# A change to a kernel

A Trainium2 kernel in Tile. Each change is traced through the code before it is run; then its result is given, and at the end why.

## The inputs

From the reference program:

~~~python
D_MODEL = 1024
BATCH = 1
SEQ = 512
DEPTH = 1
MIX_WIDTH = D_MODEL
SSM_WIDTH = MIX_WIDTH // 2
ATTN_WIDTH = MIX_WIDTH - SSM_WIDTH
SSM_GROUP = 16
SSM_GROUPS = SSM_WIDTH // SSM_GROUP
SSM_STATE = 64
HEAD_DIM = 64
N_HEADS = ATTN_WIDTH // HEAD_DIM
IDX_HEADS = 8
IDX_DIM = 64
TOPK_MAX = 256
QBLOCK = 32
NUM_BUCKETS = 32
MAX_DISTANCE = 128
EPS = 1e-6
DT_MIN = 1e-3
DT_MAX = 1e-1
SPLITS = (SSM_WIDTH, SSM_WIDTH, ATTN_WIDTH, ATTN_WIDTH, ATTN_WIDTH, ATTN_WIDTH,
          IDX_HEADS * IDX_DIM, IDX_DIM, IDX_HEADS)
IN_WIDTH = 2 * SSM_WIDTH + 4 * ATTN_WIDTH + IDX_HEADS * IDX_DIM + IDX_DIM + IDX_HEADS
POOL_WINDOWS = (2, 4, 8, 16)
N_POOL_GROUPS = len(POOL_WINDOWS)
POOL_GROUP = D_MODEL // 8
POOL_WIDTH = POOL_GROUP * N_POOL_GROUPS
N_HEADS_2 = D_MODEL // HEAD_DIM
N_KV_GROUPS = 2
HEADS_PER_GROUP = N_HEADS_2 // N_KV_GROUPS
ATTN_WIDTH_2 = N_HEADS_2 * HEAD_DIM
N_NSA_BRANCHES = 3
KV_WIDTH = N_NSA_BRANCHES * 2 * N_KV_GROUPS * HEAD_DIM
CMP_BLOCK = 32
def setup_inputs(seed=0):
    out = dict(first_inputs(seed))
    for name, value in second_inputs(seed + 1).items():
        if name != "x":
            out[name + "_2"] = value
    return out
def setup_inputs(seed=0):
    import zlib
    import numpy as np
    out = dict(_drawn_inputs(seed))
    spreads = {}
    factors = {'rel_bias': 4.714,
     'norm_g': 7.694,
     'b_ada': 8.0,
     'q_gain': 8.0,
     'k_gain': 8.0,
     'a_re': 64.0,
     'a_im': 64.0,
     'log_dt': 64.0,
     'b_re': 64.0,
     'b_im': 64.0,
     'c_re': 64.0,
     'c_im': 64.0,
     'w_glu': 3.007,
     'b_glu': 64.0,
     'q_norm_w_2': 38.002,
     'k_norm_w_2': 42.723,
     'cmp_b1_2': 64.0,
     'conv_b_2': 33.856,
     'attn_norm_w_2': 4.286,
     'pool_scale_2': 8.0,
     'cmp_pos_2': 5.92,
     'cmp_w1_2': 3.41,
     'ffn_norm_w_2': 8.0}
    for name, (base, spread) in spreads.items():
        noise = np.random.default_rng([zlib.crc32(name.encode()), seed]).standard_normal(out[name].shape)
        drawn = base * np.exp(spread * noise) if base else spread * noise
        out[name] = __import__('jax').numpy.asarray(drawn.astype(out[name].dtype))
    for name, factor in factors.items():
        out[name] = (out[name] * factor).astype(out[name].dtype)
    return out
~~~

## The kernel

This version passes the check below. Parts that the changes do not touch are left out, as marked.

~~~python
import math
from contextlib import ExitStack
import numpy as np
import concourse.bass as bass
import concourse.tile as tile
from concourse import mybir
F32 = mybir.dt.float32
F32R = mybir.dt.float32r
I32 = mybir.dt.int32
AF = mybir.ActivationFunctionType
OP = mybir.AluOpType
AX = mybir.AxisListType
PSUM = bass.MemoryType.PSUM
DRAM = bass.MemoryType.DRAM
S = 512
D = 1024
NT = 4
EPS = 1e-6
NEG = -1e30
DFF = 2752
NCMP = 31
OFF = (0, 128, 384, 768)
MIX = np.arange(512).reshape(2, 8, 2, 16).transpose(0, 2, 3, 1).reshape(-1)
def shape_constants():
    f = np.float32
    c = {}
    eye = np.eye(128, dtype=f)
    causal = np.zeros((128, 512), f)
    causal[:, 384:] = np.where(np.arange(128)[None, :] > np.arange(128)[:, None], NEG, 0.0)
    c["consts"] = np.concatenate([eye, eye[::-1], causal[:, 384:]], 1)
    r = np.arange(256, 640)
    dist = np.maximum(511 - r, 0)
    large = 16 + (np.log(np.maximum(dist, 1).astype(f) / f(16)) / f(math.log(8.0)) * f(16)).astype(np.int32)
    bucket = np.where(dist < 16, dist, np.minimum(large, 31))
    c["onehot"] = (bucket[None, :] == np.arange(32)[:, None]).astype(f)
    freqs = (f(10000.0) ** (-np.arange(32, dtype=f) / f(32))).astype(f)
    ang = (np.arange(S, dtype=f)[:, None] * freqs[None, :]).astype(f)
    tok = lambda a: a.reshape(NT, 128, -1).transpose(1, 0, 2).reshape(128, -1)
    c["rope"] = np.concatenate([tok(np.cos(ang)), tok(np.sin(ang))], 1).astype(f)
    t = np.arange(16)
    fix = np.zeros((4, 16), f)
    for g, w in enumerate((2, 4, 8, 16)):
        fix[g] = w / np.minimum(t + 1, w)
    q = np.arange(S)[:, None]
    end = np.arange(32)[None, :] * 16 + 31
    ok = (end <= q) & (np.arange(32)[None, :] < NCMP)
    c["att"] = np.concatenate([causal, tok(np.where(ok, 0.0, NEG)), tok(ok), np.tile(fix.reshape(1, 64), (128, 1))], 1).astype(f)
    return c
VECS = (("c", 8), ("norm_g", 8), ("b_ada", 24), ("attn_norm", 8), ("ffn_norm", 8), ("b_glu", 4), ("pool_scale", 4),
        ("cmp_b1", 2), ("gains", 2), ("lam", 48), ("cmp_pos", 32), ("conv", 172))
def layout(inputs):
    a = {k: np.asarray(v) for k, v in inputs.items()}
    f = a["x"].dtype
    col = lambda v: v.reshape(-1, 128).T
    pairs = lambda v: v[0].reshape((16, 2) + v.shape[2:])
    v = {"c": col(a["c"]), "norm_g": col(a["norm_g"]), "b_ada": col(a["b_ada"]), "attn_norm": col(a["attn_norm_w_2"]),
         "ffn_norm": col(a["ffn_norm_w_2"]), "b_glu": col(a["b_glu"][0][MIX]), "pool_scale": col(a["pool_scale_2"]),
         "cmp_b1": col(a["cmp_b1_2"]),
         "gains": np.stack([np.concatenate([a[n][0]] * 2) for n in ("q_gain", "k_gain")], 1)}
    states = [pairs(a[n]).transpose(1, 2, 0).reshape(128, 16) for n in ("a_re", "a_im")]
    v["lam"] = np.concatenate(states + [np.repeat(pairs(a["log_dt"]).T, 64, axis=0)], 1)
    v["cmp_pos"] = np.concatenate([p.reshape(16, 128).T for p in a["cmp_pos_2"][0]], 1)
    taps = []
    for w in (a["conv_w_2"][0, 0], a["conv_w_2"][0, 1], a["conv_w_2"][0, 2], a["conv_b_2"][0]):
        g, u = w[:DFF], w[DFF:]
        rows = np.concatenate([g[:2688], g[2688:], u[2688:], u[:2688]]).reshape(43, 128)
        taps.append(rows.T)
# ... lines 68 to 75 stand in the diff
           "far_bias": row(a["rel_bias"][31]),
           "head_norm": row(np.concatenate([a["q_norm_w_2"], a["k_norm_w_2"][0]], 0)),
           "cmp_w2": np.concatenate([w for w in a["cmp_w2_2"][0] for _ in range(2)], 1)}
    for n in ("w_ada", "w_in", "w_glu", "w_out", "w_in_2", "cmp_w1_2", "w_pool_br_2", "w_attn_br_2", "w_o_2", "w_up_2", "w_down_2"):
        out[n] = a[n][0]
    out["w_ada"] = out["w_ada"].T
    cols = np.arange(out["w_in"].shape[1])
    cols[:512] = np.arange(512).reshape(4, 8, 16).transpose(0, 2, 1).reshape(-1)
    cols[512:1024] = 512 + MIX
    out["w_in"] = out["w_in"][:, cols]
    out["w_glu"] = out["w_glu"][MIX][:, MIX]
    out["w_out"] = np.concatenate([out["w_out"][MIX], out["w_out"][512:]], 0)
    out["c_row"] = row(a["c"])
    out["pool_w_2"] = a["pool_w_2"][0].reshape(512, 128)
    return {k: np.ascontiguousarray(x) for k, x in {**out, **shape_constants()}.items()}
class Kern:
    def __init__(self, ctx, tc, A, out, dbg=None):
        self.ctx, self.tc, self.nc, self.A, self.out = ctx, tc, tc.nc, A, out
        self.dbg = dbg
    def dump(self, name, ap):
        if self.dbg is not None and name in self.dbg:
            if isinstance(ap, list):
                d = self.dbg[name]
                if len(d.shape) == 3 and d.shape[2] == 1024:
                    d = d.rearrange("p t (c n) -> p (t c) n", c=2)
                for k, t in enumerate(ap):
                    self.nc.gpsimd.dma_start(d[:, k, :] if len(d.shape) == 3 else d, (t.bitcast(F32) if t.dtype == F32R else t)[:, :d.shape[-1]])
                return
            if ap.dtype == F32R:
                ap = ap.bitcast(F32)
            self.nc.gpsimd.dma_start(self.dbg[name], ap)
    def pool(self, name, **kw):
        g = self.tc.tile_pool(name=name, bufs=kw.pop("bufs", 1), **kw)
        return g
    def pg(self, name, dt=F32, shape=None):
        return self.pp.tile(shape or [128, 512], dt, name=name, tag="pg", bufs=self.npages)
    def two(self, name):
        v = self.pg(name).rearrange("p (x a c) -> p x a c", x=2, c=16)
        return [v[:, 0], v[:, 1]]
    def pages(self, name, n, dt=F32):
        return [self.pg(name, dt) for _ in range(n)]
    def ps(self, shape=(128, 512), tag="g"):
        return self.psum.tile(list(shape), F32, name="ps_" + tag, tag=tag, bufs=self.psbufs[tag])
    def split(self, src, hi, lo, scale=None, eng=None):
        nc = self.nc
        if scale is None:
            nc.scalar.copy(hi, src)
            (eng or nc.vector).tensor_tensor(out=lo, in0=src, in1=hi, op=OP.subtract)
        else:
            nc.scalar.activation(hi, src, AF.Copy, scale=scale)
            nc.vector.scalar_tensor_tensor(out=lo, in0=src, scalar=scale, in1=hi, op0=OP.mult, op1=OP.subtract)
    def mm3(self, out, l, r, start, stop):
        mm = self.nc.tensor.matmul
        mm(out, lhsT=l[0], rhs=r[0], start=start, stop=False)
        mm(out, lhsT=l[0], rhs=r[1], start=False, stop=False)
        mm(out, lhsT=l[1], rhs=r[0], start=False, stop=stop)
    def wchunk(self, pieces, kt, last=128):
        nc = self.nc
        n = sum(s.shape[1] for s in pieces)
        per = 1024 // n
        out = []
        for k0 in range(0, kt, per):
            nk = min(per, kt - k0)
            tail = last != 128 and k0 + nk == kt
            raw, hi, lo = (self.wp.tile([128, 1024], d, name=t, tag=t, bufs=self.wbufs[t])[:, :nk * n].rearrange("p (k n) -> p k n", n=n)
                           for t, d in (("wraw", F32), ("whi", F32R), ("wlo", F32R)))
            c0 = 0
            for s in pieces:
                w = s.shape[1]
                nf = nk - 1 if tail else nk
                if nf:
                    nc.sync.dma_start(raw[:, :nf, c0:c0 + w], s[k0 * 128:(k0 + nf) * 128].rearrange("(k p) n -> p k n", p=128))
                if tail:
                    nc.sync.dma_start(raw[:last, nf, c0:c0 + w], s[(k0 + nf) * 128:(k0 + nf) * 128 + last])
                c0 += w
            if nf:
                self.split(raw[:, :nf], hi[:, :nf], lo[:, :nf], eng=self.weight_lo)
            if tail:
                self.split(raw[:last, nf], hi[:last, nf], lo[:last, nf])
            out += [(hi[:last if tail and k == nf else 128, k], lo[:last if tail and k == nf else 128, k]) for k in range(nk)]
# ... lines 156 to 296 left out
    def pv_steps(self, P, n, heads, unit):
# ... lines 298 to 302 left out
        def transposed(b, js):
# ... lines 304 to 312 left out
            else:
                nc.scalar.copy(t, pt[:, :w])
# ... lines 315 to 338 left out
    def run(self, stop=None):
# ... lines 340 to 349 left out
        self.pp = ctx.enter_context(self.pool("pages"))
# ... lines 351 to 377 left out
    def block1(self):
        nc, A, tc = self.nc, self.A, self.tc
        sm = self.sm
        TT, TS, STT = nc.vector.tensor_tensor, nc.vector.tensor_scalar, nc.vector.scalar_tensor_tensor
        PTT = nc.gpsimd.tensor_tensor
# ... lines 383 to 385 left out
        self.sp = ssmp.__enter__()
        xT = self.pages("xT", 8)
        acc = self.pages("acc", 2)
# ... lines 389 to 391 left out
        hT = [self.pages("hT" + x, 8, F32R) for x in "hl"]
# ... lines 393 to 401 left out
        uhi = self.sp.tile([128, 8, 512], F32R, name="uhi", tag="TO", bufs=1)
        def fetch_u(k):
            raw[k] = self.pg("uraw")
            nc.sync.dma_start(raw[k], A["w_in"][k * 128:(k + 1) * 128, 0:512])
            wu[k] = uhi[:, k], self.sp.tile([128, 512], F32R, name="ulo", tag=f"F{'ri'[k // 4]}{k % 4}", bufs=1)
# ... lines 407 to 424 left out
        one = self.cp.tile([128, 8], F32, name="one")
# ... lines 426 to 501 left out
        U = self.pages("U", 4)
        for j in range(4):
            Y = self.pg("Y")
            nc.scalar.copy(Y.rearrange("p (t k) -> p t k", t=8), uacc[j].rearrange("p (k t) -> p t k", t=8))
            nc.scalar.dma_start(ud[j].rearrange("(t c) (g k) -> (c g) t k", t=8, g=8), Y.rearrange("p (t k) -> p t k", t=8))
        def ssm_chunks():
            yield 10.0
            for j in range(4):
                nc.sync.dma_start(U[j], ud[j])
        self.U = lambda g: U[g // 8][:, g % 8 * 64:(g % 8 + 1) * 64]
# ... lines 512 to 519 left out
        kk = self.pages("kk", 2, F32R)
        wi = sm.tile([128, 4, 8], F32, name="wi", tag="wi", bufs=1)
        iq = []
        def indexer():
            for h in range(2):
                nc.scalar.copy(kk[0][h * 64:(h + 1) * 64], kacc[0:64])
                TT(out=kk[1][h * 64:(h + 1) * 64], in0=kacc[0:64], in1=kk[0][0:64], op=OP.subtract)
            wT = self.pg("wT")
            nc.scalar.mul(wT[64:72], kacc[64:72], 8.0 ** -0.5)
            for c in range(2):
# ... lines 530 to 536 left out
                if c == 0:
# ... lines 538 to 540 left out
                    nc.scalar.copy(wi, p.rearrange("p (t h) -> p t h", t=4))
# ... lines 542 to 547 left out
        def proj(n, dst):
            s8 = sm.tile([128, 4, 8], F32, name="s8", tag="s8", bufs=2)
            def ev(j, c, p):
                if c == 0:
                    dst.append(self.pg("qk"))
                nc.scalar.copy(dst[j][:, c:c + 256], p)
# ... lines 554 to 559 left out
        def ev_v(j, c, p):
            if c == 0:
                V.append(self.pg("V"))
            nc.scalar.copy(V[j][:, c:c + 256], p)
# ... lines 564 to 572 left out
        z = self.pages("zg", 4)
# ... lines 574 to 577 left out
        self.weave(self.alongside(self.both(self.index_scores(iq, kk, wi, score), self.top_mask(score, sel)),
# ... lines 579 to 657 left out
        def z_split():
            zT.extend(self.pages("zT" + x, 4, F32R) for x in "hl")
# ... lines 660 to 685 left out
        after = fetch(0)
# ... lines 687 to 715 left out
    def rows(self, r, R=None):
# ... lines 717 to 726 left out
        nc.scalar.copy(R, p)
# ... lines 728 to 732 left out
    def stack(self, st, pq, hh, gain):
# ... lines 734 to 737 left out
        if gain is None:
            nc.scalar.copy(st[a, :w], pq[a])
# ... lines 740 to 755 left out
    def bias_table(self):
# ... lines 757 to 761 left out
        nc.scalar.copy(R[0:8, 0:384], p)
# ... lines 763 to 765 left out
    def bias_flip(self):
        nc, flip, rd = self.nc, self.flip, self.rd
        self.BT = self.pages("BT", 4)
# ... lines 769 to 774 left out
        for q in range(4):
            p = self.ps((128, 512), "t")
            nc.tensor.matmul(p, lhsT=flip, rhs=src[q], start=True, stop=True)
            nc.scalar.copy(self.BT[q], p)
            yield 1.0
    def index_scores(self, iq, kk, wi, acc):
        nc = self.nc
        for i in (1, 2, 3):
            for h in range(8):
# ... lines 784 to 786 left out
                nc.tensor.matmul(s, lhsT=q, rhs=kk[0][:, :w], start=True, stop=False)
                nc.tensor.matmul(s, lhsT=q, rhs=kk[1][:, :w], start=False, stop=True)
# ... lines 789 to 797 left out
        TT, TS = nc.vector.tensor_tensor, nc.vector.tensor_scalar
# ... lines 799 to 815 left out
    def poly_exp(self, x, n, name):
        nc, sm = self.nc, self.sp
        TT, TS, STT = nc.vector.tensor_tensor, nc.vector.tensor_scalar, nc.vector.scalar_tensor_tensor
# ... lines 819 to 832 left out
        yield 0.12
        for d in (720, 120, 24, 6, 2, 1):
            STT(out=q, in0=q, scalar=1.0 / d, in1=r, op0=OP.add, op1=OP.mult)
            yield 0.12
        TS(q, q, 1.0, None, op0=OP.add)
        yield 0.12
        TS(k, k, 8388608.0, 127.0 * 8388608.0, op0=OP.mult, op1=OP.add)
        yield 0.12
        nc.vector.tensor_copy(ii, k)
        yield 0.12
        TT(out=q, in0=q, in1=ii.bitcast(F32), op=OP.mult)
        yield 0.12
        STT(out=out, in0=x, scalar=-87.0, in1=q, op0=OP.is_ge, op1=OP.mult)
        yield 0.12
        return out
    def sincos(self, th, n):
        nc, sm = self.nc, self.sp
        TT, TS, STT = nc.vector.tensor_tensor, nc.vector.tensor_scalar, nc.vector.scalar_tensor_tensor
        mk = lambda s: sm.tile([128, n], F32, name="tr" + s, tag="tr" + s, bufs=1)
        k, r, r2, s, c, g = mk("k"), mk("r"), mk("2"), mk("s"), mk("c"), mk("g")
        TS(k, th, 1.0 / math.pi, 12582912.0, op0=OP.mult, op1=OP.add)
        yield 0.12
        TS(k, k, -12582912.0, None, op0=OP.add)
        yield 0.12
        STT(out=r, in0=k, scalar=-3.140625, in1=th, op0=OP.mult, op1=OP.add)
        yield 0.12
        STT(out=r, in0=k, scalar=-9.67502593994140625e-4, in1=r, op0=OP.mult, op1=OP.add)
        yield 0.12
        STT(out=r, in0=k, scalar=-1.509957990978376432e-7, in1=r, op0=OP.mult, op1=OP.add)
        yield 0.12
        TT(out=r2, in0=r, in1=r, op=OP.mult)
        yield 0.12
        TS(g, k, 0.5, 12582912.0, op0=OP.mult, op1=OP.add)
        yield 0.12
        TS(g, g, -12582912.0, None, op0=OP.add)
        yield 0.12
        STT(out=g, in0=k, scalar=0.5, in1=g, op0=OP.mult, op1=OP.subtract)
        yield 0.12
        TT(out=g, in0=g, in1=g, op=OP.mult)
        yield 0.12
        TS(g, g, -8.0, 1.0, op0=OP.mult, op1=OP.add)
        yield 0.12
        f = math.factorial
        TS(s, r2, -1.0 / f(15), None, op0=OP.mult)
        yield 0.12
        for d, sg in ((13, 1), (11, -1), (9, 1), (7, -1), (5, 1), (3, -1)):
            STT(out=s, in0=s, scalar=sg / f(d), in1=r2, op0=OP.add, op1=OP.mult)
            yield 0.12
        STT(out=s, in0=s, scalar=1.0, in1=r, op0=OP.add, op1=OP.mult)
        yield 0.12
        TT(out=s, in0=s, in1=g, op=OP.mult)
        yield 0.12
        TS(c, r2, 1.0 / f(16), None, op0=OP.mult)
        yield 0.12
        for d, sg in ((14, -1), (12, 1), (10, -1), (8, 1), (6, -1), (4, 1), (2, -1)):
            STT(out=c, in0=c, scalar=sg / f(d), in1=r2, op0=OP.add, op1=OP.mult)
            yield 0.12
        STT(out=c, in0=c, scalar=1.0, in1=g, op0=OP.add, op1=OP.mult)
        yield 0.12
        return s, c
    def cmul(self, eng, ore, oim, a, b, tmps, cost=0.15):
        for o, op, t, terms in ((ore, OP.subtract, tmps[:2], ((0, 0), (1, 1))), (oim, OP.add, tmps[-2:], ((0, 1), (1, 0)))):
            for v, (x, y) in zip(t, terms):
                eng.tensor_tensor(out=v, in0=a[x], in1=b[y], op=OP.mult)
                yield cost
            eng.tensor_tensor(out=o, in0=t[0], in1=t[1], op=op)
            yield cost
    def abreast(self, *streams):
        res = [None] * len(streams)
        live = dict(enumerate(streams))
        while live:
            for i in list(live):
                try:
                    yield next(live[i])
                except StopIteration as e:
                    res[i] = e.value
                    del live[i]
        return res
    def ssm_loads(self):
        w = self.pages("ssm", 3)
# ... lines 913 to 919 stand in the diff
        self.nc.scalar.dma_start(self.oh, self.A["onehot"])
    def ssm_inputs(self):
        nc, CT = self.nc, self.CT
        nc.vector.tensor_scalar(CT[1], CT[1], -1.0, None, op0=OP.mult)
        CD = self.pages("CD", 2)
        for x in range(2):
            nc.gpsimd.memset(CD[x], 0.0)
            for b in range(2):
                h = slice(b * 64, (b + 1) * 64)
                nc.gpsimd.tensor_copy(CD[x][h].rearrange("p (a b c) -> p a b c", b=2, c=16)[:, :, b, :], CT[x][h])
        self.CD = CD
    def ssm_tables(self):
        nc, A, big = self.nc, self.A, self.sp
        TT, TS, STT = nc.vector.tensor_tensor, nc.vector.tensor_scalar, nc.vector.scalar_tensor_tensor
        lam = self.col("lam")
        ar, ai = lam[:, 0:16], lam[:, 16:32]
        mk = lambda s, sh=(128, 16): big.tile(list(sh), F32, name="k" + s, tag="k" + s, bufs=1)
        PW = [mk("pw" + x, (128, 9, 16)) for x in "ri"]
        ph = [[mk("ph%d%s" % (n, x)) for x in "ri"] for n in range(2)]
        rho = [mk("rho%d" % n) for n in range(2)]
        tm = [mk("tm%d" % i, (128, 4, 16)) for i in range(4)]
        th, th2, dr, den, t1, kr, ki, t2 = (mk(x) for x in ("th", "th2", "dr", "den", "t1", "r", "i", "t2"))
        def norm():
            TT(out=den, in0=ar, in1=ar, op=OP.mult)
            yield 0.12
            TT(out=t1, in0=ai, in1=ai, op=OP.mult)
            yield 0.12
            TT(out=den, in0=den, in1=t1, op=OP.add)
            yield 0.12
            nc.vector.reciprocal(den, den)
            yield 0.12
        dt, _ = yield from self.abreast(self.poly_exp(lam[:, 32:48], 16, "dt"), norm())
        TT(out=th, in0=ar, in1=dt, op=OP.mult)
        TT(out=th2, in0=ai, in1=dt, op=OP.mult)
        yield 0.12
        er, (sn, cs) = yield from self.abreast(self.poly_exp(th, 16, "er"), self.sincos(th2, 16))
        nc.vector.memset(PW[0][:, 8, :], 1.0)
        nc.vector.memset(PW[1][:, 8, :], 0.0)
        TT(out=PW[0][:, 7, :], in0=er, in1=cs, op=OP.mult)
        TT(out=PW[1][:, 7, :], in0=er, in1=sn, op=OP.mult)
        yield 0.12
        def powers(v, one):
            at = lambda e, n: [x[:, one - e - n + 1:one - e + 1] for x in v]
            for n in (1, 2, 4):
                f = [x.to_broadcast([128, n, 16]) for x in at(n - 1, 1)]
                yield from self.cmul(nc.vector, *at(n, n), f, at(0, n), [t[:, 0:n] for t in tm])
        def coef():
            di = PW[1][:, 7, :]
            TS(dr, PW[0][:, 7, :], -1.0, None, op0=OP.add)
            yield 0.12
            TT(out=kr, in0=dr, in1=ar, op=OP.mult)
            yield 0.12
            TT(out=t1, in0=di, in1=ai, op=OP.mult)
            yield 0.12
            TT(out=ki, in0=di, in1=ar, op=OP.mult)
            yield 0.12
            TT(out=t2, in0=dr, in1=ai, op=OP.mult)
            yield 0.12
            TT(out=kr, in0=kr, in1=t1, op=OP.add)
            yield 0.12
            TT(out=ki, in0=ki, in1=t2, op=OP.subtract)
            yield 0.12
            TT(out=kr, in0=kr, in1=den, op=OP.mult)
            yield 0.12
            TT(out=ki, in0=ki, in1=den, op=OP.mult)
            yield 0.12
        yield from self.abreast(powers(PW, 7), coef())
        self.PW = PW
        B = self.Bm
        Bb = self.two("Bb")
        tb = self.two("tb") + self.two("tb")
        kb = [v[:, :, None].to_broadcast([128, 16, 16]) for v in (kr, ki)]
        yield from self.cmul(nc.vector, Bb[0], Bb[1], kb, B, tb)
        BP = [self.pages("BP" + x, 4) for x in "ri"]
        t8 = [self.pages("t8", n) for n in (4, 2)]
        sh = [128, 16, 8, 16]
        v4 = lambda t: t.rearrange("p (a t c) -> p a t c", t=8, c=16)
        pv = [PW[x][:, 1:9, :].rearrange("p e a -> p a e")[:, :, :, None].to_broadcast(sh) for x in range(2)]
        bv = [Bb[x][:, :, None, :].to_broadcast(sh) for x in range(2)]
        for q in range(4):
            s = slice(4 * q, 4 * q + 4)
            yield from self.cmul(nc.vector if q < 2 else nc.gpsimd, v4(BP[0][q]), v4(BP[1][q]), [v[:, s] for v in pv], [v[:, s] for v in bv], [v4(t) for t in t8[q // 2]], 0.62 if q < 2 else 0.0)
        self.BP = BP
        PTT = nc.gpsimd.tensor_tensor
        cur = [cs, sn]
        for n in range(3):
            o = ph[n % 2]
            PTT(out=t1, in0=cur[0], in1=cur[0], op=OP.mult)
            PTT(out=t2, in0=cur[1], in1=cur[1], op=OP.mult)
            PTT(out=dr, in0=cur[0], in1=cur[1], op=OP.mult)
            PTT(out=o[0], in0=t1, in1=t2, op=OP.subtract)
            PTT(out=o[1], in0=dr, in1=dr, op=OP.add)
            cur = o
            PTT(out=rho[n % 2], in0=er if n == 0 else rho[1 - n % 2], in1=er if n == 0 else rho[1 - n % 2], op=OP.mult)
        tab = big.tile([128, 3, 16, 64], F32, name="turn", tag="TO", bufs=1)
        self.turn, self.keep = [tab[:, x] for x in range(2)], tab[:, 2]
        for x in range(2):
            nc.gpsimd.tensor_copy(tab[:, x, :, 0], cur[x])
        nc.gpsimd.tensor_copy(tab[:, 2], rho[0][:, :, None].to_broadcast([128, 16, 64]))
        nc.gpsimd.memset(tab[:, 2, :, 0], 0.0)
# ... lines 1020 to 1032 stand in the diff
    def ssm_back(self):
        nc, PW = self.nc, self.PW
        sh = [128, 16, 8, 16]
        v4 = lambda t: t.rearrange("p (a t c) -> p a t c", t=8, c=16)
        F = [[self.sp.tile([128, 512], F32, name=f"F{x}{n}", tag=f"F{x}{n}", bufs=1) for n in range(4)] for x in "ri"]
        CT = self.CT
        pv = [PW[x][:, 7::-1, :].rearrange("p e a -> p a e")[:, :, :, None].to_broadcast(sh) for x in range(2)]
        cv = [CT[x][:, :, None, :].to_broadcast(sh) for x in range(2)]
        eng = nc.gpsimd
        t9 = [v4(t) for t in self.pages("t9", 2)]
        for n in range(4):
            q = slice(4 * n, 4 * n + 4)
            eng.tensor_tensor(out=t9[0], in0=pv[0][:, q], in1=cv[0][:, q], op=OP.mult)
            eng.tensor_tensor(out=t9[1], in0=pv[1][:, q], in1=cv[1][:, q], op=OP.mult)
            eng.tensor_tensor(out=v4(F[0][n]), in0=t9[0], in1=t9[1], op=OP.add)
            eng.tensor_tensor(out=t9[0], in0=pv[0][:, q], in1=cv[1][:, q], op=OP.mult)
            eng.tensor_tensor(out=t9[1], in0=pv[1][:, q], in1=cv[0][:, q], op=OP.mult)
            eng.tensor_tensor(out=v4(F[1][n]), in0=t9[0], in1=t9[1], op=OP.subtract)
        self.F = F
    def ssm_taps(self):
        nc, A, big = self.nc, self.A, self.sp
        TT = nc.vector.tensor_tensor
        BP, CD = self.BP, self.CD
        kk = self.ps((128, 512), "o")
        self.We = []
        for q in range(8):
            p = self.ps((128, 512), "t")
            for n in range(4):
                a, x = 2 * q + n // 2, n % 2
                b = BP[x][a // 4][:, a % 4 * 128:(a % 4 + 1) * 128]
                nc.tensor.transpose(p[:, n * 128:(n + 1) * 128], b, self.ident)
                nc.tensor.matmul(kk[:, a * 32:(a + 1) * 32], lhsT=b, rhs=CD[x][:, a * 32:(a + 1) * 32], start=x == 0, stop=x == 1)
# ... lines 1065 to 1071 stand in the diff
        nc, big = self.nc, self.sp
        PTT = nc.gpsimd.tensor_tensor
        St = [big.tile([128, 16, 65], F32, name="St" + x, tag="St" + x, bufs=1) for x in "ri"]
        flat = lambda v: v.rearrange("p a k -> p (a k)")
        wide = lambda v: v.rearrange("p (a k) -> p a k", k=64)
        for x in range(2):
            nc.gpsimd.memset(St[x][:, :, 0:1], 0.0)
        for a0 in (0, 8):
            E = []
            for x in range(2):
                p = self.ps((128, 512), "t")
                for a in range(a0, a0 + 8):
                    for b in range(2):
                        o = (a % 2 * 2 + x) * 128 + b * 64
                        nc.tensor.matmul(p[b * 64:(b + 1) * 64, (a - a0) * 64:(a - a0 + 1) * 64],
                                         lhsT=self.We[a // 2][:, o:o + 64], rhs=self.U(2 * a + b), start=True, stop=True)
                E.append(self.pg("E"))
                nc.scalar.copy(E[x], p)
                yield 0.6
            c, s = (flat(v[:, a0:a0 + 8]) for v in self.turn)
            t = [self.pg("rot") for _ in range(4)]
            PTT(out=t[0], in0=c, in1=E[0], op=OP.mult)
            PTT(out=t[1], in0=s, in1=E[1], op=OP.mult)
            PTT(out=t[0], in0=t[0], in1=t[1], op=OP.add)
            PTT(out=t[2], in0=c, in1=E[1], op=OP.mult)
            PTT(out=t[3], in0=s, in1=E[0], op=OP.mult)
            PTT(out=t[2], in0=t[2], in1=t[3], op=OP.subtract)
            for x in range(2):
                nc.vector.tensor_tensor_scan(E[x], flat(self.keep[:, a0:a0 + 8]), t[2 * x], 0.0, OP.mult, OP.add)
            PTT(out=t[0], in0=c, in1=E[0], op=OP.mult)
            PTT(out=t[1], in0=s, in1=E[1], op=OP.mult)
            PTT(out=St[0][:, a0:a0 + 8, 1:65], in0=wide(t[0]), in1=wide(t[1]), op=OP.subtract)
            PTT(out=t[2], in0=c, in1=E[1], op=OP.mult)
            PTT(out=t[3], in0=s, in1=E[0], op=OP.mult)
# ... lines 1106 to 1112 stand in the diff
    def ssm_out(self, z):
        nc = self.nc
        zi = self.pages("zi", 4)
        zd = self.dr.tile([4, 128, S], F32, name="zdram")
        for q in range(2):
            p = [self.ps((128, 512), "t") for _ in range(2)]
            for m in range(8):
# ... lines 1120 to 1126 stand in the diff
                        nc.tensor.matmul(o[b], lhsT=self.F[x][a // 4][s, a % 4 * 128:(a % 4 + 1) * 128], rhs=self.St[x][s, a, 0:64],
                                         start=False, stop=x == 1)
                yield 1.3
            for b in range(2):
                O = self.pg("O")
                nc.scalar.copy(O, p[b])
                nc.scalar.dma_start(zd[2 * q + b], O)
        yield 2.0
        for n in range(4):
            nc.sync.dma_start(zi[n].rearrange("p (t k) -> p t k", t=8), zd[n].rearrange("(t c) (g k) -> (c g) t k", t=8, g=8))
        yield 0.0
        for n in range(4):
            nc.scalar.activation(z[n].rearrange("p (k t) -> p t k", t=8), zi[n].rearrange("p (t k) -> p t k", t=8), AF.Gelu_apprx_tanh)
        self.dump("z", z)
    def block2(self):
        nc, A, sm = self.nc, self.A, self.sm
        TT, TS, STT = nc.vector.tensor_tensor, nc.vector.tensor_scalar, nc.vector.scalar_tensor_tensor
        PTT = nc.gpsimd.tensor_tensor
        pgrp = self.tc.tile_pool(name="group", bufs=1)
        self.grp = pgrp.__enter__()
        p2 = self.tc.tile_pool(name="mix", bufs=1)
        self.sp = p2.__enter__()
        hT = self.hT
        w_in = A["w_in_2"]
        kv = [self.pg("kv") for _ in range(NT)]
        V = [self.pg("V") for _ in range(2)]
        V = [V[j // 2][:, j % 2 * 256:j % 2 * 256 + 256] for j in range(NT)]
        sq16 = [sm.tile([128, 4, 8], F32, name=f"sq16{g}", tag=f"sq16{g}", bufs=1) for g in range(2)]
        sk6 = sm.tile([128, 4, 6], F32, name="sk6", tag="sk6", bufs=1)
        G = sm.tile([128, 4, 48], F32, name="G", tag="G", bufs=1)
        def sumsq(p, n, dst, j):
            s = sm.tile([128, 256], F32, name="sq5", tag="q256", bufs=2)
            nc.scalar.activation(s[:, :n], p, AF.Square, scale=rt(j))
            nc.vector.tensor_reduce(dst, s[:, :n].rearrange("p (h d) -> p h d", d=64), axis=AX.X, op=OP.add)
        def ev_k(j, b, p):
            nc.scalar.activation(kv[j][:, b * 128:(b + 1) * 128], p[:, 0:128], AF.Copy, scale=rt(j))
            sumsq(p[:, 0:128], 128, sk6[:, j, 2 * b:2 * b + 2], j)
            if b == 0:
                nc.scalar.activation(kv[j][:, 384:512], p[:, 128:256], AF.Copy, scale=rt(j))
                return
            nc.scalar.activation(V[j][:, (b - 1) * 128:b * 128], p[:, 128:256], AF.Copy, scale=rt(j))
            if b == 2:
                nc.scalar.activation(G[:, j, :], p[:, 256:304], AF.Tanh, scale=rh[:, j:j + 1])
                TS(G[:, j, :], G[:, j, :], 0.5, 0.5, op0=OP.mult, op1=OP.add)
        cols = {}
        rt = lambda j: cols["r"][:, j:j + 1]
        rh = sm.tile([128, 4], F32, name="rh", tag="rh", bufs=1)
        for b, n in ((0, 256), (1, 256), (2, 304)):
            ws = self.wchunk([w_in[:, 1536 + 256 * b:1536 + 256 * b + n]], 8)
            if b:
                for j in range(4):
                    self.go(self.tn_chain(hT, 8, ws, j, lambda p: ev_k(j, b, p)))
                continue
            accs = [self.ps((128, 256), "gggo"[j]) for j in range(4)]
            for ks in (range(7), (7,)):
                for j in range(4):
                    self.go(self.chain(accs[j], lambda k: (hT[0][k][:, j * 128:(j + 1) * 128], hT[1][k][:, j * 128:(j + 1) * 128]), lambda k: ws[k], 8, ks))
                    if len(ks) > 1 and j == 2:
                        cols["r"] = self.stats(self.acc)
                        TS(rh, cols["r"], 0.5, None, op0=OP.mult)
                    if len(ks) == 1:
                        ev_k(j, b, accs[j])
            R = self.rows(cols["r"])
        self.dump("hT2", hT[0])
        self.dump("x1T", self.x)
        xd = self.dr.tile([D, S], F32, name="xdram")
        for k in range(8):
            nc.scalar.dma_start(xd[k * 128:(k + 1) * 128], self.x[k])
        self.rope_tables()
        qr = [[self.pg("qr") for _ in range(2)] for _ in range(NT)]
        def q_proj(g):
            def ev_q(j, c, p):
                nc.scalar.activation(qr[j][g][:, c:c + 256], p, AF.Copy, scale=rt(j))
                sumsq(p, 256, sq16[g][:, j, c // 64:c // 64 + 4], j)
            yield from self.gemm_tn(hT, 8, w_in, 512 + g * 512, 512, ev_q)
        def rope_q(g):
            yield 1.5
            rq = self.rstd(sq16[g].rearrange("p a b -> p (a b)"), 64, 32, sm, "rq").rearrange("p (t h) -> p t h", t=4)
            yield 1.0
            yield from self.rope_q(qr, rq, g)
# ... lines 1207 to 1211 left out
        u = self.pages("u", 4)
# ... lines 1213 to 1218 left out
        m0 = self.pages("m0", 8)
# ... lines 1220 to 1286 left out
        fill = self.both(self.gemm_nt(ypool, 4, self.cols(A["w_pool_br_2"], 0, D), lambda j, p: nc.scalar.copy(m0[j], p)), fill)
# ... lines 1288 to 1324 left out
    def rope_tables(self):
        nc, A = self.nc, self.A
        PTT = nc.gpsimd.tensor_tensor
        cs = self.pg("cs").rearrange("p (x t d) -> p x t d", x=4, t=4)
        nc.scalar.dma_start(cs[:, 0:2], A["rope"].rearrange("p (x t d) -> p x t d", x=2, t=4))
        wv = self.load("head_norm", self.sp).rearrange("p (n d) -> p n d", n=4)
# ... lines 1331 to 1333 left out
        for n in range(4):
            t = self.sp.tile([128, 512], F32, name="rt", tag="rt", bufs=1) if n == 0 else self.pg("rt")
# ... lines 1336 to 1343 left out
        TT, PTT = nc.vector.tensor_tensor, nc.gpsimd.tensor_tensor
# ... lines 1345 to 1355 left out
    def rope_k(self, kv, rk, out):
        nc = self.nc
        TT, PTT = nc.vector.tensor_tensor, nc.gpsimd.tensor_tensor
        k0 = self.pg("k0")
        kd = self.pages("kd", 4)
        out += [k0, kd]
        for b in range(3):
            for t in range(NT):
# ... lines 1364 to 1368 left out
                bb = self.sp.tile([128, 2, 2, 32], F32, name="krb", tag="krb", bufs=2)
# ... lines 1370 to 1397 left out
    def compress(self, kv, kd, kcs, Vcs, cw1):
        nc, A, sm, sp = self.nc, self.A, self.sm, self.sp
        TT = nc.vector.tensor_tensor
        yield 10.0
        k0 = kd[0]
        for n in range(2):
            w1 = self.compress_weights(1) if n else cw1
            w2 = self.load("cmp_w2", sp, cols=slice(n * 128, n * 128 + 128), tag="cw2", bufs=1)
            KS = sp.tile([128, 3, 256], F32, name="KS", tag="KS", bufs=1)
# ... lines 1407 to 1411 left out
            for g in range(2):
                gs = slice(g * 64, g * 64 + 64)
                nc.scalar.copy(KS[0:64, g, :], p[gs, 0:512:2])
# ... lines 1415 to 1424 left out
            if n == 0:
                hid = sp.tile([128, 2, 32], F32, name="hid", tag="hid", bufs=1)
# ... lines 1427 to 1434 left out
            else:
                hid = sp.tile([128, 2, 4, 32], F32, name="hid4", tag="hid4", bufs=1)
# ... lines 1437 to 1450 left out
        TT, PTT = nc.vector.tensor_tensor, eng.tensor_tensor
# ... lines 1452 to 1464 left out
        PTT(out=c, in0=c, in1=mx[:, :, :, None].to_broadcast(sh), op=OP.subtract)
        nc.scalar.activation(c, c, AF.Exp)
        PTT(out=c, in0=c, in1=cmul[:, :, None, :].to_broadcast(sh), op=OP.mult)
# ... lines 1468 to 1472 left out
        TT(out=r, in0=r, in1=G[:, :, h0 * 3:h0 * 3 + 12:3], op=OP.mult)
        PTT(out=c, in0=c, in1=r[:, :, :, None].to_broadcast(sh), op=OP.mult)
        return c
    def cmp_stack(self, c):
# ... lines 1477 to 1481 left out
        nc.scalar.copy(t, pt)
        return t
    def pool_window(self, u, pooled):
        nc, A = self.nc, self.A
        PTT = nc.gpsimd.tensor_tensor
        fix = self.load("att", self.sp, cols=slice(768, 832), tag="fix").rearrange("p (g t) -> p g t", g=4)
# ... lines 1488 to 1504 left out
    def pool_mixer(self, pooled, y):
        nc, A = self.nc, self.A
        pw = self.wchunk([A["pool_w_2"]], 4)
        for g in range(4):
            p = self.ps((128, 512), "o")
            self.mm3(p, pw[g], pooled[g], True, True)
            yh, yl = (self.sp.tile([128, 512], F32R, name=f"yp{g}{v}", tag=f"yp{g}{v}", bufs=1) for v in "hl")
# ... lines 1512 to 1515 left out
    def ffn(self):
        nc, A = self.nc, self.A
        TT, STT = nc.vector.tensor_tensor, nc.vector.scalar_tensor_tensor
# ... lines 1519 to 1564 left out
        def up_last():
            def ev(i, p):
                c = conv(p, 21)
                v = self.fp.tile([128, 512], F32, name="vlast", tag="conv", bufs=6)
                nc.scalar.copy(v[0:64], c[64:128])
# ... lines 1570 to 1591 left out
def kernel(**inputs):
# ... lines 1593 to 1596 left out
    for name, value in layout(inputs).items():
        arrays[f"in_{name}_dram"] = value
        A[name] = nc.dram_tensor(f"in_{name}_dram", value.shape, mybir.dt.from_np(value.dtype), kind="ExternalInput").ap()
# ... lines 1600 to 1603 left out
    return np.ascontiguousarray(r.results[0]["out_0_dram"].T)[None]
~~~

## The check

Each version is built for the chip and then run in the instruction-level simulator with its race detector on. The run must end, and the outputs must be finite and agree with the reference within bounds. A version can fail by a data race, a semaphore race, a deadlock, NaN or inf, wrong values, a read of memory that it has not written, or a refusal by the build. The simulator fills memory that was never written with NaN and refuses most reads of bytes that still belong to an earlier tile. Tile gives a tile its slot at its first write; tiles of one tag take their slots in the order in which the code first writes them, while other ready work may be reordered; a deadlock over slots is found when the kernel is built.

## Change 1, to the kernel above

~~~diff
--- before.py
+++ after.py
@@ -68,8 +68,8 @@
     v["conv"] = np.concatenate(taps, 1)
     b = [pairs(a[n]).transpose(1, 2, 0, 3).reshape(128, 256) for n in ("b_re", "b_im")]
     c = [pairs(a[n]).transpose(1, 3, 0, 2).reshape(128, 256) for n in ("c_re", "c_im")]
-    skip = np.zeros((128, 16, 32), f)
-    skip[112 + np.arange(16), np.arange(16)] = a["d_skip"][0].reshape(32, 16).T
+    skip = np.zeros((128, 32, 16), f)
+    skip[112 + np.arange(16), :, np.arange(16)] = a["d_skip"][0].reshape(32, 16).T
     row = lambda w: np.tile(w.reshape(1, -1), (128, 1))
     out = {"xT": a["x"][0].T, "vecs": np.concatenate([v[n] for n, _ in VECS], 1),
            "ssm": np.concatenate(b + c + [skip.reshape(128, 512)], 1), "rel_bias": a["rel_bias"],
@@ -913,7 +913,7 @@
         for i in range(3):
             self.nc.sync.dma_start(w[i], self.A["ssm"][:, i * 512:(i + 1) * 512])
         self.Bm, self.CT = ([v[:, x * 256:(x + 1) * 256].rearrange("p (a c) -> p a c", c=16) for x in range(2)] for v in w[:2])
-        self.skip = w[2].rearrange("p (c g) -> p c g", c=16)
+        self.skip = w[2].rearrange("p (g c) -> p g c", c=16)
         self.rb = self.load("rel_bias", self.sp)
         self.rb31 = self.load("far_bias")
         self.oh = self.pg("oh")[0:32, 0:384]
@@ -1020,13 +1020,14 @@
         tw = [self.pg("tw").rearrange("p (a k) -> p a k", a=16) for _ in range(2)]
         n = 1
         while n < 64:
-            g = [v[:, :, n - 1] for v in self.turn]
-            PTT(out=t1, in0=g[0], in1=g[0], op=OP.mult)
-            PTT(out=t2, in0=g[1], in1=g[1], op=OP.mult)
-            PTT(out=t1, in0=t1, in1=t2, op=OP.add)
-            nc.gpsimd.tensor_scalar(t1, t1, -0.5, 1.5, op0=OP.mult, op1=OP.add)
-            for v in g:
-                PTT(out=v, in0=v, in1=t1, op=OP.mult)
+            if n == 8:
+                g = [v[:, :, n - 1] for v in self.turn]
+                PTT(out=t1, in0=g[0], in1=g[0], op=OP.mult)
+                PTT(out=t2, in0=g[1], in1=g[1], op=OP.mult)
+                PTT(out=t1, in0=t1, in1=t2, op=OP.add)
+                nc.gpsimd.tensor_scalar(t1, t1, -0.5, 1.5, op0=OP.mult, op1=OP.add)
+                for v in g:
+                    PTT(out=v, in0=v, in1=t1, op=OP.mult)
             f = [v[:, :, n - 1:n].to_broadcast([128, 16, n]) for v in self.turn]
             yield from self.cmul(nc.gpsimd, *[v[:, :, n:2 * n] for v in self.turn], f, [v[:, :, 0:n] for v in self.turn], [v[:, :, 0:n] for v in tw], 0.0)
             n *= 2
@@ -1065,7 +1066,7 @@
             self.We.append(self.pg("We"))
             nc.scalar.copy(self.We[q], p)
             yield 1.0
-        KK = self.pg("KK").rearrange("p (c g) -> p c g", c=16)
+        KK = self.pg("KK").rearrange("p (g c) -> p g c", c=16)
         TT(out=KK, in0=kk.rearrange("p (g c) -> p c g", c=16), in1=self.skip, op=OP.add)
         self.KK = KK
     def ssm_scan(self):
@@ -1106,7 +1107,7 @@
             self.scanned = PTT(out=St[1][:, a0:a0 + 8, 1:65], in0=wide(t[2]), in1=wide(t[3]), op=OP.add)
         self.St = St
         self.ssm_back()
-        self.TO = self.sp.tile([128, 8, 16, 32], F32, name="TO", tag="TO", bufs=1)
+        self.TO = self.sp.tile([128, 8, 32, 16], F32, name="TO", tag="TO", bufs=1)
         nc.gpsimd.memset(self.TO.rearrange("p a b c -> p (a b c)"), 0.0)
         for r in range(8):
             nc.scalar.dma_start(self.TO[0:128 - r * 16, 7 - r], self.KK[r * 16:128])
@@ -1120,7 +1121,7 @@
                 a = q * 8 + m
                 o = [v[:, m * 64:(m + 1) * 64] for v in p]
                 for b in range(2):
-                    nc.tensor.matmul(o[b], lhsT=self.TO[:, :, :, 2 * a + b], rhs=self.U(2 * a + b), start=True, stop=False)
+                    nc.tensor.matmul(o[b], lhsT=self.TO[:, :, 2 * a + b], rhs=self.U(2 * a + b), start=True, stop=False)
                 for x in range(2):
                     for b in range(2):
                         s = slice(b * 64, b * 64 + 64)
~~~

### Trace

1. Hunks in order.
 - `layout`: `skip` becomes (128, 32, 16), indexed [partition, g, c]; it is packed into `ssm` columns 1024 to 1535.
 - `ssm_loads`: the `self.skip` view of page `w[2]` becomes [128, 32, 16], axes g, c.
 - `ssm_tables`: the renormalisation of `self.turn` runs only when `n == 8`. It touches `t1`, `t2` and tile `turn` (tag TO).
 - `ssm_taps`: the `KK` view (tag pg) becomes [128, 32, 16]. The following `TT` is a context line, unaltered.
 - `ssm_scan`: tile `TO` becomes [128, 8, 32, 16].
 - `ssm_out`: `lhsT` becomes `self.TO[:, :, 2 * a + b]`.

2. Host array. In `skip[112 + np.arange(16), :, np.arange(16)] = ...`, the two index arrays are separated by a slice, so numpy puts the indexed axis first and the target shape is (16, 32). The right side is `reshape(32, 16).T`, also (16, 32), as c by g. For c = 3, g = 5, the value goes to skip[115, 5, 3]. The old code wrote skip[115, 3, 5]. Only the order of the last two axes moved. `skip.reshape(128, 512)` still gives 512 columns, so the loop of three loads at `i * 512` is unaffected.

3. The device view of skip. `w[2].rearrange("p (g c) -> p g c", c=16)` places column g*16 + c at [g, c], which agrees with step 2. All 512 columns are written by the load `i = 2`. Shape: [128, 32, 16].

4. Renormalisation. `n` takes 1, 2, 4, 8, 16, 32. Before, each trip multiplied entry n-1 by 1.5 - 0.5|g|^2. Now only entry 7 is treated, before entries 8 to 15 are formed. Does anything lose its writer? `t1` and `t2` are written inside the block and read inside the block. The `f` and `cmul` lines read `turn` and `tw`. Entry 0 was written by `nc.gpsimd.tensor_copy(tab[:, x, :, 0], cur[x])`. Trip n = 1 reads entry 0 and writes entry 1; trip n = 8 reads 0 to 7; trip n = 32 reads 0 to 31 and writes 32 to 63. No read is left without a writer.

5. Could magnitude drift now give wrong values? Three squarings in the `cur` loop multiply the relative magnitude error of cs, sn by 8. Entry k then carries about k+1 times the error of entry 0. With an fp32 error near 1e-7 in cs and sn, entry 0 is off near 1e-6 and entry 7 near 1e-5 before its correction. Entries 8 to 15 multiply the corrected entry 7 by entries 0 to 7, so they stay near 1e-5. After that, 16 to 63 reach several 1e-5. The forward rotation uses c, s and the back rotation uses the same table, so a magnitude error enters as a factor close to 1. The tolerance is not printed, but an error of this size is an unlikely cause of failure.

6. Removed work and waits. Same-engine program order on GpSimd is not a barrier between Q7 cores, as the Trainium skill states under the GPSIMD engine. Here the dependencies run through tiles `t1`, `t2` and `tab`, whose waits are derived from accesses, so dropping instructions drops only their own dependencies. The remaining `cmul` still depends on the previous trip through `turn`.

7. The tap sum. The source is PSUM tile `kk`, [128, 512]. The matmul writes `kk[:, a * 32:(a + 1) * 32]` with `rhs=CD[x][:, a * 32:(a + 1) * 32]`. `CD` is filled as `"p (a b c) -> p a b c", b=2, c=16`, so column = a*32 + b*16 + c = g*16 + c with g = 2a + b. Thus `kk` is in (g c) order.
 The consumer is `TT(out=KK, in0=kk.rearrange("p (g c) -> p c g", c=16), in1=self.skip, op=OP.add)`.
 Shapes before the change: out [128, 16, 32], in0 [128, 16, 32], in1 [128, 16, 32].
 Shapes after: out [128, 32, 16], in0 [128, 16, 32], in1 [128, 32, 16].
 in0 kept the c-outer view while both others became g-outer. Question: is there a reading under which these still match? No: 16 against 32 on axis 1 and 32 against 16 on axis 2; neither is 1, so no broadcast applies.

8. Suppose the operands were nevertheless streamed by count, 512 each. Element 0: kk column 0 (g 0, c 0), skip (g 0, c 0), out (0, 0). Element 1: in0 is (c 0, g 1), kk column 16; skip and out are (g 0, c 1). Element 17: in0 is (c 0, g 17), kk column 272; out is (g 1, c 1). Element 511: in0 is (c 15, g 31), the same as out. So almost every tap would go to a foreign group and channel, and values would be wrong. No path makes this line correct.

9. Which comes first? The printed elementwise calls keep the shapes of all operands equal, even where a flat operand would stream the same elements. `PTT(out=St[0][:, a0:a0 + 8, 1:65], in0=wide(t[0]), in1=wide(t[1]), ...)` reshapes contiguous pages to [128, 8, 64] only to match the strided output. The scan flattens `keep` to match `E[x]`. Operands that differ are given explicit `to_broadcast`. That usage points to a shape requirement at the call. The Trainium skill does not say how the builder treats unequal free shapes, so this part is an inference.

10. The remaining places. `TO` has 8*32*16 = 4096 elements, 16 KiB per partition, as before; the memset flattens all of it. The DMA `self.TO[0:128 - r * 16, 7 - r]` against `self.KK[r * 16:128]` has [128 - 16r, 32, 16] on both sides: r = 0 gives 128 rows, r = 4 gives 64, r = 7 gives 16. They match.

11. `self.TO[:, :, 2 * a + b]` is [128, 8, 16], M = 128, in order (t, c). The old slice `[:, :, :, 2 * a + b]` gave the same shape and order. First g is 0; last, q = 1, m = 7, b = 1, is 31. The partition step is unchanged and the inner step is now 1 element. The operand is legal.

12. Weighing. Hosts, skip, TO and the matmul slice moved consistently, and the thinner renormalisation looks numerically harmless. The `TT` in `ssm_taps` is certain to be at fault on every schedule: an operand of 16 by 32 is added to one of 32 by 16. The forecast is a refusal while the kernel is being built, at that call. Were the mismatch admitted, the permuted taps of step 8 would give wrong values instead.

Verdict before the run: the build refuses it (chance of passing: 2 in 100).

### Result

The version was refused by the build.

~~~text
AssertionError: matmul: the stationary operand (lhsT) lowers to [[4096, 128], [512, 8], [1, 16]], which must be a [K, M] pattern with exactly one free dimension (got 3 dims including the partition dim); slice or rearrange lhsT so its free dims merge (the compiler back end: "RHS AP can only have one free dimension")
  line 193, in weave: for ask in main:
  line 216, in alongside: ask = next(streams[i], None)
  line 205, in both: yield from g
  line 1124, in ssm_out: nc.tensor.matmul(o[b], lhsT=self.TO[:, :, 2 * a + b], rhs=self.U(2 * a + b), start=True, stop=False)
~~~

## Trying a fix

The message stops at the `ssm_out` matmul. Its `lhsT`, `self.TO[:, :, 2 * a + b]`, lowers to 128 partitions with row 4096, then [512, 8] for t and [1, 16] for c. One free dimension needs the t step to equal 16 times the c step. The old slice had steps 512 and 32, and 16 * 32 = 512, so it merged to [32, 128]. The new `TO` line puts g between t and c, and 16 * 1 is not 512. A repair must give each g 128 evenly spaced weights; tile order (g, t, c) does so and keeps c innermost, as the change intends. The memset is indifferent, while the DMA destination and the slice must follow. The `TT` of steps 7 and 8 did not stop this build, but its `in0` still needs g c order.

~~~diff
--- before.py
+++ after.py
@@ -1068,5 +1068,5 @@
             yield 1.0
         KK = self.pg("KK").rearrange("p (g c) -> p g c", c=16)
-        TT(out=KK, in0=kk.rearrange("p (g c) -> p c g", c=16), in1=self.skip, op=OP.add)
+        TT(out=KK, in0=kk.rearrange("p (g c) -> p g c", c=16), in1=self.skip, op=OP.add)
         self.KK = KK
     def ssm_scan(self):
@@ -1108,8 +1108,8 @@
         self.St = St
         self.ssm_back()
-        self.TO = self.sp.tile([128, 8, 32, 16], F32, name="TO", tag="TO", bufs=1)
+        self.TO = self.sp.tile([128, 32, 8, 16], F32, name="TO", tag="TO", bufs=1)
         nc.gpsimd.memset(self.TO.rearrange("p a b c -> p (a b c)"), 0.0)
         for r in range(8):
-            nc.scalar.dma_start(self.TO[0:128 - r * 16, 7 - r], self.KK[r * 16:128])
+            nc.scalar.dma_start(self.TO[0:128 - r * 16, :, 7 - r], self.KK[r * 16:128])
     def ssm_out(self, z):
         nc = self.nc
@@ -1122,5 +1122,5 @@
                 o = [v[:, m * 64:(m + 1) * 64] for v in p]
                 for b in range(2):
-                    nc.tensor.matmul(o[b], lhsT=self.TO[:, :, 2 * a + b], rhs=self.U(2 * a + b), start=True, stop=False)
+                    nc.tensor.matmul(o[b], lhsT=self.TO[:, 2 * a + b], rhs=self.U(2 * a + b), start=True, stop=False)
                 for x in range(2):
                     for b in range(2):
~~~

`self.TO[:, 2 * a + b]` has steps 16 and 1 over counts 8 and 16, which merge to [1, 128] in the same (t, c) order. `TO` keeps 4096 elements. Each DMA has [128 - 16r, 32, 16] on both sides; its destination runs are now 16 elements, at most 128 * 32 = 4096 of them, far under the descriptor limit. The tap sum pairs equal g and c. What remains is the thinner renormalisation, whose drift looks small, so a pass is likely. Chance of passing: 89 in 100.

The patched version passed the check.

The run confirms the cure for the check: the patched version builds and its outputs pass; it was not run on a chip. Nothing is over-ordered. The change's t-outermost `TO` is given up for g outermost, so a DMA row's one destination run of 512 elements becomes 32 runs of 16; c stays innermost. No run tested the `in0` hunk alone, so its need rests on the arithmetic of step 8.

## Why change 1 failed

The rule comes from the message: a matmul's `lhsT` must lower to a [K, M] pattern with exactly one free dimension. What protected the passing kernel was g as the innermost axis of `TO`: slicing it away left t and c adjacent and evenly spaced. The second rule is that elementwise operands must agree in axis order; before the change all three views of the tap sum were c, g.

On a chip. The build refuses this version, so no program exists and nothing reaches a chip.

The trace in hindsight. The outcome came by a wrong cause. Step 9 claimed that usage "points to a shape requirement at the call"; this was a guess, and the build passed that `TT` and stopped later in `ssm_out`. Step 11 decided against the real fault with "The operand is legal". In step 12 the refusal "at that call" is false, and "moved consistently" holds for the indexing of the matmul slice but not for the steps that its axes must merge by. Step 5 overstates the drift: the corrected entry 7 is also a factor of entries 15, 31 and 63, so by the step's own model no entry from 16 to 63 carries more than about 7 times the error of entry 0, near 1e-5 at most and not several 1e-5.

The mismatch found in steps 7 and 8 exists as a second fault; its wrong values were not run. The patched version does not have it, since `in0` now reads `"p (g c) -> p g c"`. That version keeps the renormalisation at `n == 8` only, so the accuracy doubt of step 5 is settled for this check.

To carry over. When the axes of a tile sliced for a matmul's `lhsT` are reordered, compute step and count of each remaining free axis with a count above 1 and check that outer step equals inner step times inner count; equal shape and order do not show that they merge.
